# A change to a kernel

A Trainium2 kernel in raw Bass. Each change is traced through the code before it is run; then its result is given, and at the end why.

## The inputs

From the reference program:

~~~python
D_MODEL = 1024
BATCH = 1
SEQ = 1024
DEPTH = 1
DEC_BATCH = 8
DEC_SEQ = 16
PAST_LEN = 512
CHUNK = 64
H_RET = 8
RET_DK = 64
RET_DV = 64
RET_THETA = 10000.0
N_Q_HEADS = 8
N_KV_HEADS = 2
HEAD_DIM = 64
Q_PER_KV = N_Q_HEADS // N_KV_HEADS
WINDOW = 128
WIN_CHUNKS = WINDOW // CHUNK
ROPE_THETA = 500000.0
ROPE_DIM = HEAD_DIM // 4
MIX_WIDTH = H_RET * RET_DV + N_Q_HEADS * HEAD_DIM
IN_WIDTH = 2 * H_RET * RET_DK + 2 * H_RET * RET_DV + N_Q_HEADS * HEAD_DIM + 2 * N_KV_HEADS * HEAD_DIM
PEER_HEADS = 8
PEER_NKEYS = 128
PEER_EXPERTS = PEER_NKEYS * PEER_NKEYS
PEER_TOPK = 16
PEER_DKH = 128
PEER_BLOCK = 128
NORM_EPS = 1e-6
NEG_INF = -1e30
kernel_name = 'hybrid_retention_swa_peer_step'
_drawn_inputs = setup_inputs
def setup_inputs(seed: int = 0) -> dict:
    key = jax.random.key(seed)
    ks = jax.random.split(key, 16)
    def nrm(k, shape, scale):
        return jax.random.normal(k, shape, jnp.float32) * scale
    return {
        'x_prompt': nrm(ks[0], (BATCH, SEQ, D_MODEL), 1.0),
        'x_sample': nrm(ks[1], (DEC_BATCH, DEC_SEQ, D_MODEL), 1.0),
        'state_ret': nrm(ks[2], (DEPTH, DEC_BATCH, H_RET, RET_DK, RET_DV), 0.5),
        'cache_swa_k': nrm(ks[3], (DEPTH, DEC_BATCH, WINDOW, N_KV_HEADS, HEAD_DIM), 1.0),
        'cache_swa_v': nrm(ks[4], (DEPTH, DEC_BATCH, WINDOW, N_KV_HEADS, HEAD_DIM), 1.0),
        'norm_mix': 1.0 + nrm(ks[5], (DEPTH, D_MODEL), 0.02),
        'w_in': nrm(ks[6], (DEPTH, D_MODEL, IN_WIDTH), D_MODEL ** -0.5),
        'attn_sinks': nrm(ks[7], (DEPTH, N_Q_HEADS), 0.5),
        'w_out': nrm(ks[8], (DEPTH, MIX_WIDTH, D_MODEL), MIX_WIDTH ** -0.5),
        'norm_ffn': 1.0 + nrm(ks[9], (DEPTH, D_MODEL), 0.02),
        'peer_w_q': nrm(ks[10], (DEPTH, D_MODEL, PEER_HEADS * 2 * PEER_DKH), D_MODEL ** -0.5),
        'peer_keys': nrm(ks[11], (DEPTH, PEER_HEADS, 2, PEER_NKEYS, PEER_DKH), PEER_DKH ** -0.5),
        'peer_u': nrm(ks[12], (DEPTH, PEER_EXPERTS, D_MODEL), D_MODEL ** -0.5),
        'peer_v': nrm(ks[13], (DEPTH, PEER_EXPERTS, D_MODEL), 0.5),
        'norm_final': 1.0 + nrm(ks[14], (D_MODEL,), 0.02),
    }
def setup_inputs(seed=0):
    import zlib
    import numpy as np
    out = dict(_drawn_inputs(seed))
    spreads = {}
    factors = {'attn_sinks': 52.097, 'norm_final': 8.237}
    for name, (base, spread) in spreads.items():
        noise = np.random.default_rng([zlib.crc32(name.encode()), seed]).standard_normal(out[name].shape)
        drawn = base * np.exp(spread * noise) if base else spread * noise
        out[name] = __import__('jax').numpy.asarray(drawn.astype(out[name].dtype))
    for name, factor in factors.items():
        out[name] = (out[name] * factor).astype(out[name].dtype)
    return out
~~~

## The kernel

This version passes the check below. Parts that the changes do not touch are left out, as marked.

~~~python
from contextlib import ExitStack
import numpy as np
import concourse.bass as bass
from concourse import mybir
F32 = mybir.dt.float32
F32R = mybir.dt.float32r
U32 = mybir.dt.uint32
ALU = mybir.AluOpType
ACT = mybir.ActivationFunctionType
AX = mybir.AxisListType
P = 128
D = 1024
KC = D // P
SEQ = 1024
STREAMS = 8
DEC = 16
PAST = 512
PROMPT_TILES = SEQ // P
TILES = PROMPT_TILES + 1
SAMPLE = PROMPT_TILES
TOKENS = TILES * P
HEADS = 8
PAIRS = HEADS // 2
HD = 64
# ... lines 25 to 27 left out
IN_W = 2816
EPS = 1e-6
# ... lines 30 to 33 left out
LOWEST = -3.0e38
Z_Q, Z_K, Z_V, Z_G, Z_QA, Z_KA, Z_VA = 0, 512, 1024, 1536, 2048, 2560, 2688
BANK = 512
# ... lines 37 to 39 left out
TOPK = 16
CHOSEN = PEER_HEADS * TOPK
BLOCKS = 3
BT = TILES // BLOCKS
# ... lines 44 to 95 left out
class Chain:
    def __init__(self, eng, sem, base=0):
        self.eng, self.sem, self.base, self.n = eng, sem, base, 0
    def after(self, ins):
        self.n += 1
        ins.then_inc(self.sem, 1)
        self.eng.wait_ge(self.sem, self.base + self.n)
def stage_mix(nc, psum, dr):
    X, TAB, MODE, WIN, WOUT = dr["x"], dr["tile_tab"], dr["mode_tab"], dr["w_in"], dr["w_out"]
    with ExitStack() as ctx:
        def sb(name, shape, dt=F32):
            return ctx.enter_context(nc.sbuf_tensor(name + "_sb", shape, dt))
        def sem(name):
            return ctx.enter_context(nc.semaphore(name))
        w_in = sb("w_in", [P, KC * IN_W])
        w_inv = w_in[:, :].rearrange("p (k n) -> p k n", k=KC)
        w_out = sb("w_out", [P, KC, D])
        ident = sb("ident", [P, P])
        gain = sb("gain_mix", [P, D])
# ... lines 115 to 130 stand in the diff
        qaT = sb("qaT", [P, PAIRS, P])
        kaT = sb("kaT", [P, KV, 2, P])
        v_prev = sb("v_prev", [P, P])
        scT = sb("scT", [P, 2, PAIRS, P])
        S = sb("S", [P, PAIRS, P])
# ... lines 136 to 142 stand in the diff
        gsum = sb("gsum", [P, HEADS])
        gvar = sb("gvar", [P, HEADS])
        gstd = sb("gstd", [P, HEADS])
        grstd = sb("grstd", [P, HEADS])
        mx = sb("mx", [P, HEADS])
        nmx = sb("nmx", [P, HEADS])
        sk = sb("sk", [P, HEADS])
# ... lines 150 to 158 stand in the diff
        vc = over(2048, 1024).rearrange("p (b e) -> p b e", b=STREAMS)
        S0 = over(3072, 4096).rearrange("p (q b e) -> p q b e", q=PAIRS, b=STREAMS)
        qaTm = over(7168, 4096).rearrange("p (q b t) -> p q b t", q=PAIRS, b=STREAMS)
        qTdm = over(11264, 4096).rearrange("p (q b t) -> p q b t", q=PAIRS, b=STREAMS)
# ... lines 163 to 169 stand in the diff
        sample_loaded = sem("sample_loaded")
        x_loaded = sem("x_loaded")
        tab_loaded = sem("tab_loaded")
        ident_made = sem("ident_made")
        init_done = sem("init_done")
        act_step = sem("act_step")
        dve_step = sem("dve_step")
# ... lines 177 to 180 left out
        z_psum = sem("z_psum")
# ... lines 182 to 188 left out
        scT_ready = sem("scT_ready")
        o_psum = sem("o_psum")
        st_psum = sem("st_psum")
        S_ready = sem("S_ready")
        gvar_ready = sem("gvar_ready")
        gstd_ready = sem("gstd_ready")
        sw_psum = sem("sw_psum")
        mx_ready = sem("mx_ready")
        p_ready = sem("p_ready")
        ske_ready = sem("ske_ready")
        pT_psum = sem("pT_psum")
# ... lines 200 to 203 left out
        cat_ready = sem("cat_ready")
        catT_psum = sem("catT_psum")
        catT_ready = sem("catT_ready")
        y_psum = sem("y_psum")
        x1_ready = sem("x1_ready")
        x1_stored = sem("x1_stored")
        shifted = sem("shifted")
# ... lines 211 to 216 stand in the diff
            eng.memset(ident[:, :], 0.0).then_inc(ident_made, 1)
            eng.wait_ge(ident_made, 1)
            eng.affine_select(out=ident[:, :], in_=ident[:, :], compare_op=ALU.not_equal, fill=1.0, base=0,
                              pattern=[[-1, P]], channel_multiplier=1).then_inc(ident_made, 1)
            eng.memset(S[:, :, :], 0.0).then_inc(init_done, 1)
            eng.memset(kaT[:, :, :, :], 0.0).then_inc(init_done, 1)
            eng.memset(v_prev[:, :], 0.0).then_inc(init_done, 1)
            eng.wait_ge(z_psum, 6 * TILES)
# ... lines 225 to 230 left out
            eng.affine_select(out=bmask, in_=bmask, compare_op=ALU.is_ge, fill=0.0, base=0,
                              pattern=[[-DEC, STREAMS]], channel_multiplier=1).then_inc(zeroed, 1)
            eng.wait_ge(zeroed, 6)
            eng.affine_select(out=bmask, in_=bmask, compare_op=ALU.is_ge, fill=0.0, base=DEC - 1,
# ... lines 235 to 261 stand in the diff
            eng.wait_ge(zeroed, 5)
            for r in range(2):
                for q in range(PAIRS):
                    eng.dma_start(S0[64 * r:64 * r + 64, q, :, 64 * r:64 * r + 64], dr["s0"][r, :, q])\
                       .then_inc(sample_loaded, 16)
            eng.dma_start(vc, dr["vc"].rearrange("b w e -> w b e")).then_inc(sample_loaded, 16)
            eng.dma_start(dr["o_ks"][:, 0:WINDOW - DEC, :], dr["kc"][:, DEC:WINDOW, :]).then_inc(out_stored, 16)
            eng.dma_start(dr["o_vs"][:, 0:WINDOW - DEC, :], dr["vc"][:, DEC:WINDOW, :]).then_inc(out_stored, 16)
            eng.wait_ge(rota_ready, 2 * TILES)
            for b in range(STREAMS):
                eng.dma_start(dr["o_ks"][b, WINDOW - DEC:, :], zs[DEC * b:DEC * (b + 1), Z_KA:Z_VA])\
                   .then_inc(out_stored, 16)
                eng.dma_start(dr["o_vs"][b, WINDOW - DEC:, :], zs[DEC * b:DEC * (b + 1), Z_VA:IN_W])\
                   .then_inc(out_stored, 16)
            eng.wait_ge(S_ready, 8 * TILES)
            for r in range(2):
# ... lines 278 to 297 stand in the diff
                                        start=(k == 0), stop=(k == KC - 1))
                    mm.then_inc(z_psum, 1)
                eng.wait_ge(rot_ready, 2 * t + 2)
                for g in range(2):
# ... lines 302 to 307 left out
                for q in range(PAIRS):
                    mm = eng.transpose(bank(0)[:, q * P:(q + 1) * P], zs[:, Z_QA + q * P:Z_QA + (q + 1) * P],
                                       ident[:, :])
                mm.then_inc(qk_psum, 1)
                for g in range(KV):
# ... lines 313 to 318 stand in the diff
                        s = slice(64 * r, 64 * r + 64)
                        mm = eng.matmul(bank(2 + r)[:, q * P:(q + 1) * P], kT[s, q, :], qT[s, q, :],
                                        start=True, stop=True)
                mm.then_inc(sc_psum, 1)
                if sample:
                    eng.wait_ge(masked_ready, 2)
                    eng.wait_ge(sample_loaded, 16 * (3 + 2 * PAIRS))
                for r in range(2):
                    for q in range(PAIRS):
# ... lines 328 to 332 left out
                        else:
                            for b in range(STREAMS):
                                eng.matmul(out[:, 0:P], qaTm[s, q, b, :], kcT[s, q // 2, b, :],
                                           start=(b == 0), stop=(b == STREAMS - 1))
# ... lines 337 to 342 stand in the diff
                        mm = eng.matmul(bank(5)[:, q * P:(q + 1) * P], kd[:, q * P:(q + 1) * P],
                                        zs[:, Z_V + q * P:Z_V + (q + 1) * P], start=True, stop=True)
                    mm.then_inc(st_psum, 1)
                eng.wait_ge(scT_ready, t + 1)
# ... lines 347 to 353 stand in the diff
                    if not sample:
                        eng.matmul(out, qTd[:, q, :], S[:, q, :], start=True, stop=False)
                    else:
                        for b in range(STREAMS):
# ... lines 358 to 363 left out
                if sample:
                    eng.wait_ge(masked_ready, 3)
                    for hh in range(HEADS):
                        q = hh // 2
                        if hh >= 1:
                            eng.wait_ge(S_ready, 8 * t + hh)
# ... lines 370 to 382 stand in the diff
                    i, g = r * PAIRS + q, hh // 4
                    out = bank(0)[:, hh * HD:(hh + 1) * HD]
                    if not sample:
                        eng.matmul(out, pT[:, 0, i, :], v_prev[:, g * HD:(g + 1) * HD], start=True, stop=False)
                    else:
                        eng.wait_ge(pTm_ready, hh + 1)
                        for b in range(STREAMS):
                            mm = eng.matmul(out, pTm[:, hh % 2, b, :], vc[:, b, g * HD:(g + 1) * HD],
                                            start=(b == 0), stop=False)
                        mm.then_inc(pTm_used, 1)
# ... lines 393 to 430 stand in the diff
                    eng.wait_ge(qk_psum, 4 * t + i + 1)
                    eng.copy(dst[:, :, :].rearrange("p q t -> p (q t)"), psum[:, src * BANK:(src + 1) * BANK])\
                       .then_inc(qkT_ready, 1)
# ... lines 434 to 441 stand in the diff
                                   accum_out=den[:, i:i + 1]).then_inc(p_ready, 1)
                eng.activation(ske[:, :], sk[:, :], ACT.Exp).then_inc(ske_ready, 1)
                for c in range(2):
                    eng.wait_ge(pT_psum, 2 * t + c + 1)
# ... lines 446 to 469 stand in the diff
                    eng.wait_ge(mode_loaded, 32)
# ... lines 471 to 477 stand in the diff
                                              spread(tab[:, T_S + 32:T_S + 64], 1, 16), ALU.mult))
                eng.tensor_tensor(qk[:, :], qk[:, :], rot[:, :], ALU.add).then_inc(rot_ready, 1)
                eng.wait_ge(rot_ready, 2 * t + 1)
                eng.tensor_tensor(kd[:, :].rearrange("p (h e) -> p h e", e=HD), qk16[:, HEADS:, :],
                                  spread(mode[:, M_DK:M_DK + HEADS], 2, HD), ALU.mult).then_inc(rot_ready, 1)
# ... lines 483 to 488 left out
                eng.tensor_tensor(za[:, :, 0:16], rota[:, :, :], rotb[:, :, :], ALU.add).then_inc(rota_ready, 1)
# ... lines 490 to 497 left out
                else:
# ... lines 499 to 502 left out
                    for dst, src in ((qaTm, qaT), (qTdm, qTd)):
                        for q in range(PAIRS):
                            own = bass.AP(dst.tensor, dst.offset + q * STREAMS * P,
                                          [dst.ap[0], [P + DEC, STREAMS], [1, DEC]])
                            last = eng.tensor_copy(own, src[:, q, :].rearrange("p (b i) -> p b i", i=DEC))
                        last.then_inc(masked_ready, 1)
                    eng.wait_ge(zs_ready, 6 * t + 5)
                    for hh in range(HEADS):
                        last = eng.tensor_tensor(vm[:, hh], spread(zs[:, Z_V + hh * HD:Z_V + (hh + 1) * HD], 1, STREAMS),
                                                 spread(bmask, 2, HD), ALU.mult)
                    last.then_inc(masked_ready, 1)
                eng.wait_ge(sc_psum, t + 1)
                eng.tensor_tensor(scT[:, :, :, :].rearrange("p r q t -> p (r q t)"), psum[:, 2 * BANK:4 * BANK],
                                  mode[:, M_MASK:M_DQ], ALU.mult).then_inc(scT_ready, 1)
                eng.wait_ge(sw_psum, t + 1)
                for r, b in ((0, 6), (1, 0)):
                    last = eng.scalar_tensor_tensor(
                        out=sm[:, 4 * r:4 * r + 4, :],
                        in0=psum[:, b * BANK:(b + 2) * BANK].rearrange("p (q s) -> p q s", q=PAIRS),
                        scalar=HD ** -0.5, in1=spread(tab[:, T_MASK:T_COLS], 1, PAIRS), op0=ALU.mult, op1=ALU.add)
                chain.after(last)
                chain.after(eng.tensor_reduce(mx[:, :], sm[:, :, :], AX.X, ALU.max))
# ... lines 525 to 530 stand in the diff
                    for q in range(PAIRS):
                        for r in range(2):
                            s = slice(64 * r, 64 * r + 64)
                            at = 5 * BANK + q * P + r * HD
                            eng.scalar_tensor_tensor(out=S[s, q, s], in0=S[s, q, s], scalar=mode[s, M_G + q:M_G + q + 1],
                                                     in1=psum[s, at:at + HD], op0=ALU.mult, op1=ALU.add)\
                               .then_inc(S_ready, 1)
                else:
                    eng.wait_ge(o_psum, t + 1)
                    for hh in range(HEADS):
# ... lines 541 to 544 left out
                        eng.scalar_tensor_tensor(out=dst, in0=dst, scalar=mode[s, M_G + q:M_G + q + 1],
                                                 in1=psum[s, 5 * BANK:6 * BANK].rearrange("p (b e) -> p b e", e=HD), op0=ALU.mult, op1=ALU.add)\
                           .then_inc(S_ready, 1)
# ... lines 548 to 554 left out
                eng.tensor_reduce(gvar[:, :], dsq8, AX.X, ALU.add).then_inc(gvar_ready, 1)
                eng.wait_ge(gstd_ready, t + 1)
# ... lines 557 to 575 left out
                for r in range(2):
                    last = eng.tensor_tensor(
                        cat[:, 512:1024].rearrange("p (q r e) -> p q r e", r=2, e=HD)[:, :, r, :],
                        psum[:, 0:BANK].rearrange("p (q r e) -> p q r e", r=2, e=HD)[:, :, r, :],
                        spread(rden[:, 4 * r:4 * r + 4], 2, HD), ALU.mult)
                last.then_inc(cat_ready, 1)
# ... lines 582 to 596 stand in the diff
        self.column = column
    def hold(self):
        self.eng.tensor_copy(self.column[:, 0:1], self.column[:, 1:2])
    def after(self, ins):
        super().after(ins)
        self.hold()
def top16(eng, chain, values, spare, best, where, groups):
    for g in range(groups):
        last = eng.max(best[:, g, 0:8], values[:, g, :])
    chain.after(last)
    for g in range(groups):
        eng.max_index(where[:, g, 0:8], best[:, g, 0:8], values[:, g, :])
        last = eng.match_replace(spare[:, g, :], best[:, g, 0:8], values[:, g, :], LOWEST)
    chain.after(last)
    for g in range(groups):
        last = eng.max(best[:, g, 8:16], spare[:, g, :])
    chain.after(last)
    for g in range(groups):
        last = eng.max_index(where[:, g, 8:16], best[:, g, 8:16], spare[:, g, :])
    chain.after(last)
def stage_route(nc, psum, dr, chosenT):
    with ExitStack() as ctx:
        def sb(name, shape, dt=F32):
            return ctx.enter_context(nc.sbuf_tensor("r_" + name, shape, dt))
        def sem(name):
            return ctx.enter_context(nc.semaphore("r_" + name))
        w_q = sb("w_q", [P, KC, SIDES * P])
        keys = sb("keys", [P, SIDES, NKEYS])
        gain = sb("gain", [P, D])
        ident = sb("ident", [P, P])
        xt = sb("xt", [P, D])
        h = sb("h", [P, D])
        hT = sb("hT", [P, KC, P])
# ... lines 630 to 640 left out
        iota = sb("iota", [P, TOPK])
# ... lines 642 to 645 left out
        ss = sb("ss", [P, 1])
        std = sb("std", [P, 1])
        rstd = sb("rstd", [P, 1])
        held = sb("held", [P, 2])
# ... lines 650 to 652 left out
        held_made = sem("held_made")
        x_loaded = sem("x_loaded")
        act_step = sem("act_step")
        dve_step = sem("dve_step")
# ... lines 657 to 660 left out
        hT_stored = sem("hT_stored")
# ... lines 662 to 665 left out
        s_used = sem("s_used")
        sc_ready = sem("sc_ready")
        e_ready = sem("e_ready")
# ... lines 669 to 673 left out
        def _(eng):
            eng.memset(ident[:, :], 0.0).then_inc(made, 1)
# ... lines 676 to 681 left out
        def _(eng):
            def load(t):
                eng.dma_start(xt[:, :], dr["x1"][t]).then_inc(x_loaded, 16)
            eng.dma_start(gain[:, :], dr["norm_ffn"].partition_broadcast(P)).then_inc(gain_loaded, 16)
            load(0)
            with eng.Fori(0, TILES - 1) as t:
# ... lines 688 to 690 left out
                eng.dma_start(dr["h2T"][t], hT[:, :, :]).then_inc(hT_stored, 16)
            eng.wait_ge(hT_ready, TILES)
            eng.dma_start(dr["h2T"][TILES - 1], hT[:, :, :]).then_inc(hT_stored, 16)
            eng.wait_ge(hT_stored, 16 * TILES)
        @block.tensor
        def _(eng):
            def front(t, first=False):
                eng.wait_ge(h_ready, t + 1)
                eng.wait_ge(s_ready, t * 4)
                for k in range(KC):
                    mm = eng.transpose(psum[:, k * P:(k + 1) * P], h[:, k * P:(k + 1) * P], ident[:, :])
                mm.then_inc(hT_psum, 1)
                eng.wait_ge(hT_ready, t + 1)
                if not first:
                    eng.wait_ge(chosenT_ready, t - 1)
                for g in range(4):
                    for i in range(4):
                        at = 4 * g + i
                        out = psum[:, (2 + g) * BANK + i * P:(2 + g) * BANK + (i + 1) * P]
                        for k in range(KC):
                            mm = eng.matmul(out, w_q[:, k, at * P:(at + 1) * P], hT[:, k, :],
                                            start=(k == 0), stop=(k == KC - 1))
                    mm.then_inc(q_psum, 1)
                for g in range(4):
                    eng.wait_ge(qT_ready, 4 * t + g + 1)
                    for i in range(4):
                        at = 4 * g + i
                        b = (6, 7, 0, 1)[g]
                        mm = eng.matmul(psum[:, b * BANK + i * P:b * BANK + (i + 1) * P], qT[:, at, :],
                                        keys[:, at, :], start=True, stop=True)
                    mm.then_inc(s_psum, 1)
# ... lines 722 to 729 left out
            with eng.Fori(1, TILES) as t:
                front(t)
                back(t - 1)
# ... lines 733 to 770 stand in the diff
            STEPS = 20
            def front(t, base):
                eng.wait_ge(std_ready, t + 1)
                Chain(eng, dve_step, base).after(eng.reciprocal(rstd[:, :], std[:, :]))
                eng.scalar_tensor_tensor(out=h[:, :], in0=xt[:, :], scalar=rstd[:, 0:1], in1=gain[:, :],
                                         op0=ALU.mult, op1=ALU.mult).then_inc(h_ready, 1)
            def back(t, base):
# ... lines 778 to 784 left out
                eng.tensor_copy(wheref[:, :, :], where[:, :, :]).then_inc(s_used, 1)
# ... lines 786 to 789 left out
                chain = Chain(eng, dve_step, base + search.n)
                eng.tensor_tensor(e[:, :, :], sc[:, :, :], sc[:, :, 0:1].to_broadcast([P, PEER_HEADS, TOPK]),
                                  ALU.subtract).then_inc(sc_ready, 1)
# ... lines 793 to 804 left out
                eng.wait_ge(e_ready, t + 1)
# ... lines 806 to 812 left out
            eng.memset(held[:, :], 0.0).then_inc(held_made, 1)
            eng.wait_ge(held_made, 1)
# ... lines 815 to 819 left out
def stage_gates(nc, psum, dr, chosenT):
    GROUP = 8
    ON_POOL, ON_ACT = 3, 3
    with ExitStack() as ctx:
        def sb(name, shape, dt=F32):
            return ctx.enter_context(nc.sbuf_tensor("g_" + name, shape, dt))
        def sem(name):
            return ctx.enter_context(nc.semaphore("g_" + name))
# ... lines 828 to 837 stand in the diff
        grid_psum = sem("grid_psum")
        grid_ready = sem("grid_ready")
        grid_stored = [sem(f"grid_stored{i}") for i in range(2)]
        GROUPS = P // GROUP
        block = ctx.enter_context(nc.Block())
        @block.gpsimd
        def _(eng):
# ... lines 845 to 856 stand in the diff
            with eng.Fori(1, TILES * GROUPS // 2) as m:
                group(m * 2, 0, False)
                group(m * 2 + 1, 1, False)
        @block.vector
        def _(eng):
# ... lines 862 to 867 stand in the diff
                for n in range(GROUP):
                    at = g * GROUP + n
                    last = eng.tensor_scalar(rows[i][:, n, :], iota[:, :], chosenT[:, 0, bass.ds(at, 1)],
                                             chosenT[:, 2, bass.ds(at, 1)], ALU.is_equal, ALU.mult)
                last.then_inc(onehot_ready, 1)
# ... lines 873 to 879 left out
        def _(eng):
            def group(g, i, first):
# ... lines 882 to 889 left out
                mm.then_inc(grid_psum, 1)
# ... lines 891 to 896 left out
        def _(eng):
            def onehots(g, i):
                for n in range(ON_ACT):
                    at = g * GROUP + ON_POOL + n
                    last = eng.activation(dist[:, i, n, :], iota[:, :], ACT.Abs, bias=chosenT[:, 1, bass.ds(at, 1)],
                                          scale=-1.0)
                last.then_inc(dist_ready, 1)
# ... lines 904 to 906 left out
            def group(t, g, i, slot, onward=True):
                eng.wait_ge(grid_psum, t * GROUPS + g + 1)
# ... lines 909 to 913 left out
            def tile(t, slot, last=False):
                with eng.Fori(0, GROUPS // 2 - last) as m:
                    group(t, m * 2, 0, slot)
                    group(t, m * 2 + 1, 1, slot)
                if last:
                    group(t, GROUPS - 2, 0, slot, False)
                    group(t, GROUPS - 1, 1, slot, False)
# ... lines 921 to 929 left out
            eng.wait_ge(grid_stored[0], 16 * (TILES // 2))
            tile(TILES - 1, 0, True)
        @block.sync
        def _(eng):
# ... lines 934 to 940 left out
            eng.wait_ge(grid_stored[0], 16 * (TILES // 2 + 1))
            eng.wait_ge(grid_stored[1], 16 * (TILES // 2))
def stage_experts(nc, psum, dr):
    COLS = NKEYS
    with ExitStack() as ctx:
        def sb(name, shape, dt=F32):
            return ctx.enter_context(nc.sbuf_tensor("e_" + name, shape, dt))
        def sem(name):
            return ctx.enter_context(nc.semaphore("e_" + name))
        gain = sb("gain", [P, D])
# ... lines 951 to 964 left out
        x1 = sb("x1", [P, BT, D])
        sq = sb("sq", [P, BT, D])
        y = sb("y", [P, BT, D])
        ss = sb("ss", [P, BT])
        std = sb("std", [P, BT])
        rstd = sb("rstd", [P, BT])
# ... lines 971 to 983 left out
        dve_step = sem("dve_step")
# ... lines 985 to 1004 left out
        def _(eng):
# ... lines 1006 to 1024 left out
            def tail(b):
                src = dr["x1"][bass.ds(b * BT, BT)].rearrange("t p n -> p t n")
                dst = dr["y"][bass.ds(b * BT, BT)].rearrange("t p n -> p t n")
                eng.dma_start(x1[:, :, :], src).then_inc(x1_loaded, 16)
                eng.wait_ge(y_ready, BT * b + BT)
                eng.dma_start(dst, y[:, :, :]).then_inc(y_stored, 16)
            eng.dma_start(gain[:, :], dr["norm_final"].partition_broadcast(P)).then_inc(gain_loaded, 16)
# ... lines 1032 to 1046 left out
        def _(eng):
# ... lines 1048 to 1083 left out
        def _(eng):
# ... lines 1085 to 1116 left out
        def _(eng):
# ... lines 1118 to 1163 left out
def program(nc, dr, stages="mrge"):
    with ExitStack() as ctx:
        psum = ctx.enter_context(nc.psum_tensor("psum", [P, 8 * BANK], F32))[:, :]
        if "m" in stages:
            stage_mix(nc, psum, dr)
        if "r" in stages:
            chosenT = ctx.enter_context(nc.sbuf_tensor("chosenT_sb", [P, 3, TOKENS], F32))[:, :, :]
            stage_route(nc, psum, dr, chosenT)
            if "chosenT" in dr:
                with nc.semaphore("dbg") as dbg, nc.Block() as block:
                    @block.sync
                    def _(eng):
# ... lines 1176 to 1218 left out
def build(nc, arrays, stages="mrge", show=()):
    dr = {}
    for name, a in arrays.items():
        dr[name] = nc.dram_tensor(name, a.shape, mybir.dt.from_np(a.dtype), kind="ExternalInput").ap()
    for name, shape in OUTPUTS.items():
        dr[name] = nc.dram_tensor(name, shape, F32, kind="ExternalOutput").ap()
    for name, shape in SCRATCH.items():
        dr[name] = nc.dram_tensor(name, shape, F32, kind="ExternalOutput" if name in show else "Internal").ap()
    if "chosenT" in show:
        dr["chosenT"] = nc.dram_tensor("chosenT", (P, 3, TOKENS), F32, kind="ExternalOutput").ap()
# ... lines 1229 to 1248 left out
~~~

## The check

Each version is built for the chip and then run in the instruction-level simulator with its race detector on. The run must end, and the outputs must be finite and agree with the reference within bounds. A version can fail by a data race, a semaphore race, a deadlock, NaN or inf, wrong values, a read of memory that it has not written, or a refusal by the build. The simulator fills memory that was never written with NaN and refuses most reads of bytes that still belong to an earlier tile.

## Change 1, to the kernel above

~~~diff
--- before.py
+++ after.py
@@ -115,16 +115,13 @@
         sinks = sb("sinks", [P, HEADS])
         mode = sb("mode", [P, M_COLS])
         tab = sb("tab", [P, T_COLS])
-        xt = sb("xt", [P, D])
+        XSLOTS = 3
+        xt = sb("xt", [P, XSLOTS * D])
         h = sb("h", [P, D])
         hT = sb("hT", [P, KC, P])
         zs = sb("zs", [P, IN_W])
-        qk = sb("qk", [P, 1024])
-        rot = sb("rot", [P, 1024])
         kd = sb("kd", [P, 512])
         kad = sb("kad", [P, KV, 2, HD])
-        rota = sb("rota", [P, 10, 16])
-        rotb = sb("rotb", [P, 10, 16])
         qT = sb("qT", [P, PAIRS, P])
         qTd = sb("qTd", [P, PAIRS, P])
         kT = sb("kT", [P, PAIRS, P])
@@ -136,7 +133,7 @@
         sm = sb("sm", [P, HEADS, 2 * P])
         pT = sb("pT", [P, 2, HEADS, P])
         cat = sb("cat", [P, D])
-        catT = hT
+        catT = sb("catT", [P, KC, P])
         ss = sb("ss", [P, 1])
         std = sb("std", [P, 1])
         rstd = sb("rstd", [P, 1])
@@ -150,9 +147,16 @@
         ske = sb("ske", [P, HEADS])
         den = sb("den", [P, HEADS])
         rden = sb("rden", [P, HEADS])
-        dev = h[:, 0:512]
-        dsq = h[:, 512:1024]
-        x1t = rot
+        sm_flat = sm[:, :, :].rearrange("p h s -> p (h s)")
+        rot = sm_flat[:, 0:1024]
+        rota = sm_flat[:, 1024:1184].rearrange("p (h e) -> p h e", e=16)
+        rotb = sm_flat[:, 1184:1344].rearrange("p (h e) -> p h e", e=16)
+        qk = pT[:, 0, :, :].rearrange("p h t -> p (h t)")
+        scT_flat = scT[:, :, :, :].rearrange("p r q t -> p (r q t)")
+        dev = scT_flat[:, 0:512]
+        dsq = scT_flat[:, 512:1024]
+        def x_slot(t):
+            return xt[:, bass.ds(t % XSLOTS * D, D)]
         def over(at, n):
             return w_in[:, at:at + n]
         kcT = over(0, 2048).rearrange("p (k b w) -> p k b w", k=KV, b=STREAMS)
@@ -163,7 +167,7 @@
         vm = over(15360, 4096).rearrange("p (h b e) -> p h b e", h=HEADS, b=STREAMS)
         pTm = over(19456, 2048).rearrange("p (s b t) -> p s b t", s=2, b=STREAMS)
         bmask = over(21504, STREAMS)
-        weights_loaded = sem("weights_loaded")
+        w_in_loaded = [sem(f"w_in_loaded{n}") for n in range(6)]
         w_out_loaded = sem("w_out_loaded")
         const_loaded = sem("const_loaded")
         mode_loaded = sem("mode_loaded")
@@ -211,6 +215,8 @@
         masked_ready = sem("masked_ready")
         zeroed = sem("zeroed")
         out_stored = sem("out_stored")
+        prompt_stored = sem("prompt_stored")
+        Z_ORDER = ((0, 1), (1, 2), (4, 3), (5, 5), (2, 4), (3, 0))
         block = ctx.enter_context(nc.Block())
         @block.gpsimd
         def _(eng):
@@ -235,27 +241,45 @@
                               pattern=[[DEC, STREAMS]], channel_multiplier=-1).then_inc(zeroed, 1)
         @block.sync
         def _(eng):
-            def tile_in(t):
-                eng.wait_ge(x1_ready, t)
-                eng.dma_start(xt[:, :], X[t]).then_inc(x_loaded, 16)
+            def x_in(t):
+                eng.dma_start(x_slot(t), X[t]).then_inc(x_loaded, 16)
+            def tab_in(t):
                 eng.dma_start(tab[:, :], TAB[t]).then_inc(tab_loaded, 16)
-            def tile_out(t):
+            def x1_out(t):
+                out = dr["x1"][t]
+                x1 = x_slot(t)
                 eng.wait_ge(x1_ready, t + 1)
-                eng.dma_start(dr["x1"][t], x1t[:, :]).then_inc(x1_stored, 16)
+                eng.dma_start(out, x1).then_inc(x1_stored, 16)
+            def turn(t, more=True):
+                table = TAB[t + 1]
+                eng.wait_ge(mx_ready, t + 1)
+                eng.dma_start(tab[:, :], table).then_inc(tab_loaded, 16)
+                x1_out(t - 1)
+                if more:
+                    x_new = X[t + 2]
+                    into = x_slot(t + 2)
+                    eng.wait_ge(x1_stored, 16 * t)
+                    eng.dma_start(into, x_new).then_inc(x_loaded, 16)
+            x_in(0)
+            tab_in(0)
             eng.dma_start(gain[:, :], dr["norm_mix"].partition_broadcast(P)).then_inc(const_loaded, 16)
             eng.dma_start(sinks[:, :], dr["sinks"].partition_broadcast(P)).then_inc(const_loaded, 16)
             eng.dma_start(mode[:, :], MODE[0]).then_inc(mode_loaded, 16)
-            with eng.Fori(0, PROMPT_TILES) as t:
-                tile_in(t)
-                tile_out(t)
-            eng.dma_start(dr["o_kp"], zs[:, Z_KA:Z_VA]).then_inc(out_stored, 16)
-            eng.dma_start(dr["o_vp"], zs[:, Z_VA:IN_W]).then_inc(out_stored, 16)
+            for t in (1, 2):
+                eng.wait_ge(x_loaded, 16 * t)
+                x_in(t)
+            eng.wait_ge(mx_ready, 1)
+            tab_in(1)
+            with eng.Fori(1, PROMPT_TILES - 1) as t:
+                turn(t)
+            turn(PROMPT_TILES - 1, False)
+            eng.wait_ge(S_ready, 8 * PROMPT_TILES)
+            eng.dma_start(dr["o_kp"], zs[:, Z_KA:Z_VA]).then_inc(prompt_stored, 16)
+            eng.dma_start(dr["o_vp"], zs[:, Z_VA:IN_W]).then_inc(prompt_stored, 16)
             for r in range(2):
                 eng.dma_start(dr["o_sp"].rearrange("(q r) d e -> r d q e", r=2)[r],
-                              S[64 * r:64 * r + 64, :, 64 * r:64 * r + 64]).then_inc(out_stored, 16)
+                              S[64 * r:64 * r + 64, :, 64 * r:64 * r + 64]).then_inc(prompt_stored, 16)
             eng.dma_start(mode[:, :], MODE[1]).then_inc(mode_loaded, 16)
-            eng.wait_ge(out_stored, 64)
-            tile_in(SAMPLE)
             eng.wait_ge(z_psum, 6 * TILES)
             for r in range(2):
                 eng.dma_start(kcT[64 * r:64 * r + 64], dr["kcT"]).then_inc(sample_loaded, 16)
@@ -278,20 +302,43 @@
                 for q in range(PAIRS):
                     eng.dma_start(dr["o_ss"][r, :, q], S0[64 * r:64 * r + 64, q, :, 64 * r:64 * r + 64])\
                        .then_inc(out_stored, 16)
-            tile_out(SAMPLE)
+            x1_out(SAMPLE - 1)
+            x1_out(SAMPLE)
             eng.wait_ge(x1_stored, 16 * TILES)
-            eng.wait_ge(out_stored, 16 * (4 + 2 + 2 * STREAMS + 2 * PAIRS))
+            eng.wait_ge(prompt_stored, 64)
+            eng.wait_ge(out_stored, 16 * (2 + 2 * STREAMS + 2 * PAIRS))
         @block.tensor
         def _(eng):
             def bank(b, n=1):
                 return psum[:, b * BANK:(b + n) * BANK]
-            def tile(t, sample):
+            def h_transposed(t):
                 eng.wait_ge(h_ready, t + 1)
                 for k in range(KC):
                     mm = eng.transpose(bank(6, 2)[:, k * P:(k + 1) * P], h[:, k * P:(k + 1) * P], ident[:, :])
                 mm.then_inc(hT_psum, 1)
+            def cat_transposed(t):
+                eng.wait_ge(cat_ready, t + 1)
+                for k in range(KC):
+                    mm = eng.transpose(bank(4, 2)[:, k * P:(k + 1) * P], cat[:, k * P:(k + 1) * P], ident[:, :])
+                mm.then_inc(catT_psum, 1)
+            def out_product(t):
+                eng.wait_ge(catT_ready, t + 1)
+                for n in range(2):
+                    for k in range(KC):
+                        mm = eng.matmul(bank(4 + n), catT[:, k, :], w_out[:, k, n * BANK:(n + 1) * BANK],
+                                        start=(k == 0), stop=(k == KC - 1))
+                mm.then_inc(y_psum, 1)
+            def turn(t, first=False, second=False, sample=False):
                 eng.wait_ge(hT_ready, t + 1)
-                for b, n in enumerate((0, 1, 4, 5, 2, 3)):
+                for i, (n, b) in enumerate(Z_ORDER):
+                    if first:
+                        eng.wait_ge(w_in_loaded[n], 16)
+                    elif b == 5:
+                        eng.wait_ge(S_ready, 8 * t)
+                    elif b == 4:
+                        eng.wait_ge(gvar_ready, t)
+                    elif b == 0:
+                        eng.wait_ge(cat_ready, t)
                     w = min(BANK, IN_W - n * BANK)
                     for k in range(KC):
                         mm = eng.matmul(bank(b)[:, 0:w], hT[:, k, :], w_inv[:, k, n * BANK:n * BANK + w],
@@ -313,6 +360,8 @@
                     mm = eng.transpose(bank(1)[:, g * P:(g + 1) * P],
                                        kad[:, g, :, :].rearrange("p c e -> p (c e)"), ident[:, :])
                 mm.then_inc(qk_psum, 1)
+                if not first:
+                    cat_transposed(t - 1)
                 eng.wait_ge(qkT_ready, 4 * t + 4)
                 for r in range(2):
                     for q in range(PAIRS):
@@ -337,6 +386,20 @@
                             mm = eng.matmul(out[:, P:2 * P], qaT[s, q, :], kaT[s, q // 2, 1, :],
                                             start=True, stop=True)
                 mm.then_inc(sw_psum, 1)
+                if not first:
+                    if second:
+                        eng.wait_ge(w_out_loaded, 16)
+                    out_product(t - 1)
+                eng.wait_ge(scT_ready, t + 1)
+                for c in range(2):
+                    for i in range(HEADS):
+                        if c == 0:
+                            eng.wait_ge(p_ready, 8 * t + i + 1)
+                        mm = eng.transpose(bank((2, 6)[c], 2)[:, i * P:(i + 1) * P],
+                                           sm[:, i, c * P:(c + 1) * P], ident[:, :])
+                    mm.then_inc(pT_psum, 1)
+                if not first:
+                    eng.wait_ge(x1_ready, t)
                 eng.wait_ge(rot_ready, 2 * t + 2)
                 if not sample:
                     for q in range(PAIRS):
@@ -347,7 +410,7 @@
                 eng.wait_ge(qTd_ready, t + 1)
                 if sample:
                     eng.wait_ge(masked_ready, 2)
-                else:
+                elif not first:
                     eng.wait_ge(S_ready, 8 * t)
                 for q in range(PAIRS):
                     out = bank(4)[:, q * P:(q + 1) * P]
@@ -370,13 +433,6 @@
                         eng.matmul(bank(5), kd[:, q * P:(q + 1) * P],
                                    vm[:, hh].rearrange("p b e -> p (b e)"), start=True, stop=True)\
                            .then_inc(st_psum, 1)
-                for c in range(2):
-                    for i in range(HEADS):
-                        if c == 0:
-                            eng.wait_ge(p_ready, 8 * t + i + 1)
-                        mm = eng.transpose(bank((2, 6)[c], 2)[:, i * P:(i + 1) * P],
-                                           sm[:, i, c * P:(c + 1) * P], ident[:, :])
-                    mm.then_inc(pT_psum, 1)
                 eng.wait_ge(pT_ready, 2 * t + 2)
                 for hh in range(HEADS):
                     q, r = hh // 2, hh % 2
@@ -393,38 +449,41 @@
                     mm = eng.matmul(out, pT[:, 1, i, :], zs[:, Z_VA + g * HD:Z_VA + (g + 1) * HD],
                                     start=False, stop=True)
                 mm.then_inc(oa_psum, 1)
-                eng.wait_ge(cat_ready, t + 1)
-                for k in range(KC):
-                    mm = eng.transpose(bank(4, 2)[:, k * P:(k + 1) * P], cat[:, k * P:(k + 1) * P], ident[:, :])
-                mm.then_inc(catT_psum, 1)
-                eng.wait_ge(catT_ready, t + 1)
-                for n in range(2):
-                    for k in range(KC):
-                        mm = eng.matmul(bank(2 + n), catT[:, k, :], w_out[:, k, n * BANK:(n + 1) * BANK],
-                                        start=(k == 0), stop=(k == KC - 1))
-                mm.then_inc(y_psum, 1)
+                if not sample:
+                    h_transposed(t + 1)
             eng.wait_ge(ident_made, 2)
             eng.wait_ge(init_done, 3)
-            eng.wait_ge(weights_loaded, 16)
-            eng.wait_ge(w_out_loaded, 16)
-            with eng.Fori(0, PROMPT_TILES) as t:
-                tile(t, False)
-            tile(SAMPLE, True)
+            h_transposed(0)
+            turn(0, first=True)
+            turn(1, second=True)
+            with eng.Fori(2, PROMPT_TILES) as t:
+                turn(t)
+            turn(SAMPLE, sample=True)
+            cat_transposed(SAMPLE)
+            out_product(SAMPLE)
         @block.scalar
         def _(eng):
-            def tile(t, sample):
+            def mean_square(t):
+                x = x_slot(t)
                 eng.wait_ge(x_loaded, 16 * t + 16)
-                chain = Chain(eng, act_step, t)
-                chain.after(eng.activation(cat[:, :], xt[:, :], ACT.Square, accum_out=ss[:, :]))
+                Chain(eng, act_step, t).after(eng.activation(cat[:, :], x, ACT.Square, accum_out=ss[:, :]))
                 eng.activation(std[:, :], ss[:, :], ACT.Sqrt, bias=EPS, scale=1.0 / D).then_inc(std_ready, 1)
+            def hT_copy(t):
                 eng.wait_ge(hT_psum, t + 1)
                 eng.copy(hT[:, :, :].rearrange("p k t -> p (k t)"), psum[:, 6 * BANK:8 * BANK])\
                    .then_inc(hT_ready, 1)
-                for b, n in enumerate((0, 1, 4, 5, 2, 3)):
+            def catT_copy(t):
+                eng.wait_ge(catT_psum, t + 1)
+                eng.copy(catT[:, :, :].rearrange("p k t -> p (k t)"), psum[:, 4 * BANK:6 * BANK])\
+                   .then_inc(catT_ready, 1)
+            def turn(t, first=False, sample=False):
+                for i, (n, b) in enumerate(Z_ORDER):
                     w = min(BANK, IN_W - n * BANK)
-                    eng.wait_ge(z_psum, 6 * t + b + 1)
-                    if b == 3:
+                    eng.wait_ge(z_psum, 6 * t + i + 1)
+                    if n == 5 and not first:
                         eng.wait_ge(shifted, t)
+                    if sample and n == 4:
+                        eng.wait_ge(prompt_stored, 64)
                     eng.activation(zs[:, n * BANK:n * BANK + w], psum[:, b * BANK:b * BANK + w],
                                    ACT.Silu if n == 3 else ACT.Copy).then_inc(zs_ready, 1)
                 for i, (src, dst) in enumerate(((6, qT), (7, kT), (0, qaT))):
@@ -434,8 +493,10 @@
                 eng.wait_ge(qk_psum, 4 * t + 4)
                 eng.copy(kaT[:, :, 1, :], psum[:, BANK:BANK + 256].rearrange("p (g t) -> p g t", g=KV))\
                    .then_inc(qkT_ready, 1)
-                eng.wait_ge(gvar_ready, t + 1)
-                eng.activation(gstd[:, :], gvar[:, :], ACT.Sqrt, bias=EPS, scale=1.0 / HD).then_inc(gstd_ready, 1)
+                if not first:
+                    catT_copy(t - 1)
+                if not sample:
+                    mean_square(t + 1)
                 eng.wait_ge(mx_ready, t + 1)
                 for i in range(HEADS):
                     eng.activation(sm[:, i, :], sm[:, i, :], ACT.Exp, bias=nmx[:, i:i + 1],
@@ -446,24 +507,36 @@
                     src = (2, 6)[c]
                     eng.copy(pT[:, c, :, :].rearrange("p h t -> p (h t)"), psum[:, src * BANK:(src + 2) * BANK])\
                        .then_inc(pT_ready, 1)
-                eng.wait_ge(catT_psum, t + 1)
-                eng.copy(catT[:, :, :].rearrange("p k t -> p (k t)"), psum[:, 4 * BANK:6 * BANK])\
-                   .then_inc(catT_ready, 1)
-            eng.dma_start(w_inv, WIN.rearrange("(k p) n -> p k n", p=P)).then_inc(weights_loaded, 16)
+                if not sample:
+                    hT_copy(t + 1)
+                eng.wait_ge(gvar_ready, t + 1)
+                eng.activation(gstd[:, :], gvar[:, :], ACT.Sqrt, bias=EPS, scale=1.0 / HD).then_inc(gstd_ready, 1)
+            for n, _ in Z_ORDER:
+                cols = slice(n * BANK, min((n + 1) * BANK, IN_W))
+                eng.dma_start(w_inv[:, :, cols], WIN.rearrange("(k p) n -> p k n", p=P)[:, :, cols])\
+                   .then_inc(w_in_loaded[n], 16)
             eng.dma_start(w_out[:, :, :], WOUT.rearrange("(k p) n -> p k n", p=P)).then_inc(w_out_loaded, 16)
             eng.wait_ge(init_done, 3)
-            with eng.Fori(0, PROMPT_TILES) as t:
-                tile(t, False)
-            tile(SAMPLE, True)
+            mean_square(0)
+            hT_copy(0)
+            turn(0, first=True)
+            with eng.Fori(1, PROMPT_TILES) as t:
+                turn(t)
+            turn(SAMPLE, sample=True)
+            catT_copy(SAMPLE)
         @block.vector
         def _(eng):
             STEPS = 14
-            def tile(t, sample):
-                chain = Chain(eng, dve_step, STEPS * t)
+            def norm(t, chain):
                 eng.wait_ge(std_ready, t + 1)
                 chain.after(eng.reciprocal(rstd[:, :], std[:, :]))
-                eng.scalar_tensor_tensor(out=h[:, :], in0=xt[:, :], scalar=rstd[:, 0:1], in1=gain[:, :],
+                eng.scalar_tensor_tensor(out=h[:, :], in0=x_slot(t), scalar=rstd[:, 0:1], in1=gain[:, :],
                                          op0=ALU.mult, op1=ALU.mult).then_inc(h_ready, 1)
+            def residual(t):
+                eng.wait_ge(y_psum, t + 1)
+                eng.tensor_tensor(x_slot(t), x_slot(t), psum[:, 4 * BANK:6 * BANK], ALU.add).then_inc(x1_ready, 1)
+            def turn(t, first=False, sample=False):
+                chain = Chain(eng, dve_step, STEPS * t + 1)
                 eng.wait_ge(tab_loaded, 16 * t + 16)
                 eng.wait_ge(zs_ready, 6 * t + 2)
                 if sample:
@@ -471,7 +544,6 @@
                 z16 = zs[:, 0:1024].rearrange("p (h e) -> p h e", e=HD)
                 qk16 = qk[:, :].rearrange("p (h e) -> p h e", e=HD)
                 rot16 = rot[:, :].rearrange("p (h e) -> p h e", e=HD)
-                eng.wait_ge(x1_stored, 16 * t)
                 eng.tensor_tensor(qk16, z16, spread(tab[:, T_C:T_C + HD], 1, 16), ALU.mult)
                 eng.tensor_tensor(rot16[:, :, 0:32], z16[:, :, 32:64], spread(tab[:, T_S:T_S + 32], 1, 16), ALU.mult)
                 chain.after(eng.tensor_tensor(rot16[:, :, 32:64], z16[:, :, 0:32],
@@ -525,6 +597,10 @@
                 chain.after(eng.tensor_tensor(mx[:, :], mx[:, :], sinks[:, :], ALU.max))
                 eng.tensor_tensor(sk[:, :], sinks[:, :], mx[:, :], ALU.subtract)
                 eng.tensor_scalar(nmx[:, :], mx[:, :], -1.0, None, ALU.mult).then_inc(mx_ready, 1)
+                if not first:
+                    residual(t - 1)
+                if not sample:
+                    norm(t + 1, chain)
                 if not sample:
                     eng.wait_ge(st_psum, t + 1)
                     eng.wait_ge(o_psum, t + 1)
@@ -582,15 +658,16 @@
                 if not sample:
                     eng.tensor_copy(kaT[:, :, 0, :], kaT[:, :, 1, :])
                     eng.tensor_copy(v_prev[:, :], zs[:, Z_VA:IN_W]).then_inc(shifted, 1)
-                eng.wait_ge(y_psum, t + 1)
-                eng.tensor_tensor(x1t[:, :], xt[:, :], psum[:, 2 * BANK:4 * BANK], ALU.add).then_inc(x1_ready, 1)
-                assert chain.n == STEPS, chain.n
+                assert chain.n == STEPS - sample
             eng.wait_ge(const_loaded, 32)
             eng.wait_ge(mode_loaded, 16)
             eng.wait_ge(init_done, 3)
-            with eng.Fori(0, PROMPT_TILES) as t:
-                tile(t, False)
-            tile(SAMPLE, True)
+            norm(0, Chain(eng, dve_step))
+            turn(0, first=True)
+            with eng.Fori(1, PROMPT_TILES) as t:
+                turn(t)
+            turn(SAMPLE, sample=True)
+            residual(SAMPLE)
 class SearchChain(Chain):
     def __init__(self, eng, sem, base, column):
         super().__init__(eng, sem, base)
@@ -733,38 +810,42 @@
             back(TILES - 1)
         @block.scalar
         def _(eng):
-            def front(t):
+            def front(t, first):
                 chain = Chain(eng, act_step, t)
                 eng.wait_ge(x_loaded, 16 * t + 16)
                 chain.after(eng.activation(qT[:, 0:KC, :].rearrange("p k t -> p (k t)"), xt[:, :], ACT.Square,
                                            accum_out=ss[:, :]))
                 eng.activation(std[:, :], ss[:, :], ACT.Sqrt, bias=EPS, scale=1.0 / D).then_inc(std_ready, 1)
                 eng.wait_ge(hT_psum, t + 1)
-                eng.wait_ge(hT_stored, 16 * t)
+                if not first:
+                    eng.wait_ge(hT_stored, 16 * t)
                 eng.copy(hT[:, :, :].rearrange("p k t -> p (k t)"), psum[:, 0:2 * BANK]).then_inc(hT_ready, 1)
                 for g in range(4):
                     eng.wait_ge(q_psum, 4 * t + g + 1)
                     eng.copy(qT[:, 4 * g:4 * g + 4, :].rearrange("p s t -> p (s t)"),
                              psum[:, (2 + g) * BANK:(3 + g) * BANK]).then_inc(qT_ready, 1)
-                eng.wait_ge(s_used, t)
+                if not first:
+                    eng.wait_ge(sc_ready, t)
+                    eng.activation(e[:, :, :], e[:, :, :], ACT.Exp).then_inc(e_ready, 1)
+                    eng.wait_ge(s_used, t)
                 for g in range(4):
                     b = (6, 7, 0, 1)[g]
                     eng.wait_ge(s_psum, 4 * t + g + 1)
                     eng.copy(s[:, 4 * g:4 * g + 4, :].rearrange("p s t -> p (s t)"),
                              psum[:, b * BANK:(b + 1) * BANK]).then_inc(s_ready, 1)
             def back(t):
-                eng.wait_ge(sc_ready, t + 1)
-                eng.activation(e[:, :, :], e[:, :, :], ACT.Exp).then_inc(e_ready, 1)
                 eng.wait_ge(chosen_psum, t + 1)
                 eng.copy(chosenT[:, :, bass.ds(t * P, P)],
                          psum[:, 2 * BANK:2 * BANK + 3 * P].rearrange("p (c t) -> p c t", c=3))\
                    .then_inc(chosenT_ready, 1)
             eng.dma_start(w_q[:, :, :], dr["w_q"].rearrange("(k p) n -> p k n", p=P)).then_inc(w_loaded, 16)
             eng.dma_start(keys[:, :, :], dr["keysT"]).then_inc(w_loaded, 16)
-            front(0)
+            front(0, True)
             with eng.Fori(1, TILES) as t:
-                front(t)
+                front(t, False)
                 back(t - 1)
+            eng.wait_ge(sc_ready, TILES)
+            eng.activation(e[:, :, :], e[:, :, :], ACT.Exp).then_inc(e_ready, 1)
             back(TILES - 1)
         @block.vector
         def _(eng):
@@ -828,10 +909,14 @@
         iota = sb("iota", [P, P])
         rows = [sb(f"rows{i}", [P, GROUP, P]) for i in range(2)]
         cols = [sb(f"cols{i}", [P, GROUP, P]) for i in range(2)]
+        held = sb("held", [P, 4])
+        pool_cols = sb("pool_cols", [P, 2, ON_POOL])
         dist = sb("dist", [P, 2, ON_ACT, P])
         grid = sb("grid", [P, 2, NKEYS, P])
         made = sem("made")
         onehot_ready = sem("onehot_ready")
+        held_made = sem("held_made")
+        pool_cols_chosen = sem("pool_cols_chosen")
         pool_cols_ready = sem("pool_cols_ready")
         dist_ready = sem("dist_ready")
         act_cols_ready = sem("act_cols_ready")
@@ -845,12 +930,13 @@
             eng.iota(iota[:, :], pattern=[[1, P]], base=0, channel_multiplier=0,
                      allow_small_or_imprecise_dtypes=True).then_inc(made, 1)
             eng.wait_ge(made, 1)
+            eng.memset(held[:, :], 0.0).then_inc(held_made, 1)
+            eng.wait_ge(held_made, 1)
             def group(g, i, first):
-                if not first:
-                    eng.wait_ge(grid_psum, g - 1)
+                eng.wait_ge(pool_cols_chosen, g + 1)
+                eng.tensor_tensor(held[:, i:i + 1], held[:, 2:3], held[:, 3:4], ALU.add)
                 for n in range(ON_POOL):
-                    last = eng.tensor_scalar(cols[i][:, n, :], iota[:, :], chosenT[:, 1, bass.ds(g * GROUP + n, 1)],
-                                             None, ALU.is_equal)
+                    last = eng.tensor_scalar(cols[i][:, n, :], iota[:, :], pool_cols[:, i, n:n + 1], None, ALU.is_equal)
                 last.then_inc(pool_cols_ready, 1)
             group(0, 0, True)
             group(1, 1, True)
@@ -862,6 +948,8 @@
             def group(g, i, first):
                 if not first:
                     eng.wait_ge(grid_psum, g - 1)
+                eng.tensor_copy(pool_cols[:, i, :], chosenT[:, 1, bass.ds(g * GROUP, ON_POOL)])\
+                   .then_inc(pool_cols_chosen, 1)
                 for n in range(ON_POOL + ON_ACT, GROUP):
                     eng.tensor_scalar(cols[i][:, n, :], iota[:, :], chosenT[:, 1, bass.ds(g * GROUP + n, 1)], None,
                                       ALU.is_equal)
~~~

### Trace

1. The hunks in order.
 - SBUF: `xt` becomes three slots. `qk`/`rot`/`rota`/`rotb` become views of `pT`/`sm`, `dev`/`dsq` become views of `scT`, and `catT` gets its own tensor.
 - Semaphores: `w_in_loaded[6]` and `prompt_stored` are new.
 - Sync: new prologue, `turn`, and tail.
 - Tensor: `Z_ORDER` gives z new banks. The `cat` transposes and the output product move one turn later, the product into banks 4 and 5. The `pT` transposes move earlier.
 - Scalar: `mean_square(t+1)` and `hT_copy(t+1)` are pipelined, and `gstd` moves later.
 - Vector: `norm` and `residual` are split off.
 - Route: Exp moves into `front`.
 - Gates: `held`, `pool_cols` and `pool_cols_chosen` are new.

2. SBUF space. `w_in` 90112, `w_out` 32768, `ident`+`gain` 4608, `xt` 12288, `h`+`hT` 8192, `zs` 11264, `kd`+`kad` 3072, `qT`/`qTd`/`kT`/`qaT` 8192, `kaT`+`v_prev` 2560, `scT`+`S` 6144, `sm`+`pT` 16384, and `cat`+`catT` 8192 sum to 203776 bytes. Small tensors add about 450. Growth over the old version is 8192 + 4096 - 9472 = 2816 bytes. The Trainium skill's SBUF page puts usable space near 208 KiB, 212992 bytes. That leaves about 8700 for `mode` and `tab`, whose full widths are left out. `mode` holds at least 1024 mask columns and `tab` at least 384, so the sum cannot be finished, and nothing printed overflows.

3. Do the aliases hold? `qk` at turn t overwrites `pT[:,0]` of t-1. Its reader is the attention product, which increments `oa_psum`, and vector consumed that product when building `cat`. `rot` overwrites `sm`, whose transposes precede the same product. `sm` is rewritten after vector has used `rot`. `dev` overwrites `scT` after `o_psum`, past PE's read. These close.

4. `cat` as scratch: `mean_square(t+1)` follows `catT_copy(t-1)`, which waited for `catT_psum`. Vector writes the next `cat` after `norm(t+1)` waited for `std_ready`. That closes too. `h` is rewritten by `norm(t+1)` after z(t), which needed the transposed h(t).

5. Chain counts: `norm(0)` uses step 1. Turn t starts at 14t+1 and makes 13 steps of its own plus one in `norm(t+1)`, ending at 14t+15, the next base. The sample turn makes 13, as asserted.

6. PSUM across turns. z into bank 5 waits `S_ready` 8t, bank 4 waits `gvar_ready` t, and bank 0 waits `cat_ready` t. Banks 1, 2 and 3 follow PE's waits on `p_ready` and `pT_ready`. The `pT` transposes into banks 2 and 3 wait for `scT_ready` t+1. The o and state products in banks 4 and 5 wait for `x1_ready` t.

7. PSUM within a turn. z chunk n=3 now sits in bank 0 and is copied by scalar as `zs_ready` 6t+6. PE then writes bank 0 with `qaT` transposes. Chunk n=2 in bank 4 is copied as 6t+5, and `cat_transposed(t-1)` writes bank 4 before PE waits for `qkT_ready` 4t+4. Does something order the copies first? The printed `rot_ready` 2t+2 rests on vector's wait for `zs_ready` 6t+2 only. PE's lines between the qk transposes and bank 0 are left out, as are vector's just before `rota`. A wait may stand there, so this remains a possible data race, not an established one.

8. Sync prologue on `x_loaded`: X[0] is issued, then 16 is awaited before X[1], and 32 before X[2]. The first two targets are each met by exactly one load. X[2] should bring the count to 48, which `mean_square(2)` awaits in scalar turn 1.

9. Sync `turn(1)`: it waits `mx_ready` 2, issues the table load, waits `x1_ready` 1, stores, waits `x1_stored` 16, then issues X[3] on `x_loaded`. Does any of these imply that X[2] has landed?
 - `mx_ready` 2 comes from vector after scores, which need `qkT_ready` 8. Scalar posts that before `mean_square(2)`.
 - `x1_ready` 1 comes from `residual(0)`, which needs `y_psum` 1, hence `catT_ready` 1. Scalar's `catT_copy(0)` stands before `mean_square(2)`. In vector, `residual(0)` stands before `norm(2)`.
 - PE runs `out_product(0)` before any `p_ready` wait of turn 1, so turn 1's Exp, which follows `mean_square(2)`, is not an ancestor.
 - `x1_stored` 16 is the count of the slot 0 store, which sync issues after X[2].
 None of them rests on the wait for `x_loaded` 48.

10. A middle trip, t=4: X[5] was issued in `turn(3)` and should give 96. X[6] is issued after `mx_ready` 5, `x1_ready` 4 and `x1_stored` 64. The newest load whose `x_loaded` wait they rest on is X[4], through `norm(4)` in vector turn 3 (count 80). Again sync issues the new load without a wait on `x_loaded`. The last issuing trip is t=6, with X[8].

11. The Trainium skill's DMA page says each engine's completion adds separately, completion is not FIFO per issuing engine, and two in-flight DMAs sharing a semaphore can satisfy a wait before the earlier has landed. So `x_loaded` 48 can be met by increments of X[2] mixed with those of X[3] if both are in flight. Distinct slots would not help then, because the reader's slot would be the unproved one. In `turn(1)` sync has no `x_loaded` wait, unlike the prologue.

12. Other DMA counts. `tab_loaded` for t+1 is issued after `mx_ready` t+1, which needed table t. `x1_stored` is awaited each looping turn, and at the end only in total. `prompt_stored` has four stores and a wait for the full 64. Each `w_in_loaded[n]` has one load. `zs` n=4 in the sample waits for `prompt_stored`, and MODE[1] follows `S_ready` 64. These close.

13. Route: in turn t scalar waits `sc_ready` t, posted by back(t-1), whose scores were copied in the previous scalar front. `s_used` precedes it, and no cycle is visible. Gates: `pool_cols` is rewritten after `grid_psum` g-1, which implies the slot's Pool work is done. Pool waits for `pool_cols_chosen` g+1 and `held` is set first. These close.

14. Weighing: the missing `x_loaded` wait follows wholly from printed lines and starts in `turn(1)`, when X[3] is issued. The bank 0 and bank 4 question depends on lines left out. Aliases, chains and cycles closed. The forecast is a semaphore race on `x_loaded`, with a PSUM data race as the alternative. A pass would need the checker to treat same-queue loads as ordered.

Verdict before the run: it fails with a semaphore race (chance of passing: 30 in 100).

### Result

The version passed the check.

## Why change 1 passed

A near version failed with a semaphore race:

~~~text
SemaphoreRace: SP (I-155) increments semaphore 152:out_stored from 64 to 80 and is not ordered after Activation (I-1304)'s wait for it >= 64, which can be met by SP (I-137) (incremented it to 16), SP (I-138) (incremented it to 32), SP (I-139) (incremented it to 48), SP (I-140) (incremented it to 64) and also by SP (I-138) (incremented it to 32), SP (I-139) (incremented it to 48), SP (I-140) (incremented it to 64) and this update: on hardware the wait may pass after either.
~~~

From that version to this one:

~~~diff
--- before.py
+++ after.py
@@ -216,4 +216,5 @@
         zeroed = sem("zeroed")
         out_stored = sem("out_stored")
+        prompt_stored = sem("prompt_stored")
         Z_ORDER = ((0, 1), (1, 2), (4, 3), (5, 5), (2, 4), (3, 0))
         block = ctx.enter_context(nc.Block())
@@ -274,9 +275,9 @@
             turn(PROMPT_TILES - 1, False)
             eng.wait_ge(S_ready, 8 * PROMPT_TILES)
-            eng.dma_start(dr["o_kp"], zs[:, Z_KA:Z_VA]).then_inc(out_stored, 16)
-            eng.dma_start(dr["o_vp"], zs[:, Z_VA:IN_W]).then_inc(out_stored, 16)
+            eng.dma_start(dr["o_kp"], zs[:, Z_KA:Z_VA]).then_inc(prompt_stored, 16)
+            eng.dma_start(dr["o_vp"], zs[:, Z_VA:IN_W]).then_inc(prompt_stored, 16)
             for r in range(2):
                 eng.dma_start(dr["o_sp"].rearrange("(q r) d e -> r d q e", r=2)[r],
-                              S[64 * r:64 * r + 64, :, 64 * r:64 * r + 64]).then_inc(out_stored, 16)
+                              S[64 * r:64 * r + 64, :, 64 * r:64 * r + 64]).then_inc(prompt_stored, 16)
             eng.dma_start(mode[:, :], MODE[1]).then_inc(mode_loaded, 16)
             eng.wait_ge(z_psum, 6 * TILES)
@@ -305,5 +306,6 @@
             x1_out(SAMPLE)
             eng.wait_ge(x1_stored, 16 * TILES)
-            eng.wait_ge(out_stored, 16 * (4 + 2 + 2 * STREAMS + 2 * PAIRS))
+            eng.wait_ge(prompt_stored, 64)
+            eng.wait_ge(out_stored, 16 * (2 + 2 * STREAMS + 2 * PAIRS))
         @block.tensor
         def _(eng):
@@ -482,5 +484,5 @@
                         eng.wait_ge(shifted, t)
                     if sample and n == 4:
-                        eng.wait_ge(out_stored, 64)
+                        eng.wait_ge(prompt_stored, 64)
                     eng.activation(zs[:, n * BANK:n * BANK + w], psum[:, b * BANK:b * BANK + w],
                                    ACT.Silu if n == 3 else ACT.Copy).then_inc(zs_ready, 1)
~~~

The place the near run pins is the scalar wait before the sample tile's `n == 4` copy. The next copy, `n == 5`, overwrites the `zs` columns that the `o_kp` and `o_vp` stores read. In the near version that wait was `eng.wait_ge(out_stored, 64)`, and later sync DMAs also raised `out_stored`. Sync's `eng.wait_ge(z_psum, 6 * TILES)` depends on PE, not on this scalar wait or on the completion of the four prompt stores. So I-155, likely the first later store, could replace I-137's increment.

Here the four prompt stores alone raise `prompt_stored`, to exactly 64, so 64 means all four. The final totals agree: 64, and 16 * (2 + 16 + 8) = 416 on `out_stored`.

The rule is the message's, and the Trainium skill's DMA page agrees: a count that more than one set of the DMAs in flight can meet does not say which landed.

`x_loaded` has a similar shape. In the printed code nothing orders `eng.dma_start(into, x_new)` for X[3] after the scalar wait for 48, but sync first waits for `x1_stored` 16, whose store it issued behind X[2] on the same queue. The checker reported nothing: by the Trainium skill's DMA page each engine's increment lands only after every earlier write from that engine, and both copies move 128 partitions over 16 engines, so `x1_stored` 16 covers X[2] and its increments. The pass does not show that this is safe on a chip (not run).

The trace in hindsight. Steps 9 to 11 turned an unproved order on `x_loaded` into a forecast that the check would fail. Their ordering argument did not follow what the wait for `x1_stored` shows about the x load issued before that store, and the run reported no race. The printed code of `turn`, with the DMA page, shows why.

Step 14 said a pass would need the checker "to treat same-queue loads as ordered". That is false as an explanation: the near message counts an increment from SP I-155 against earlier ones from SP.

Step 12 closed with "`prompt_stored` has four stores and a wait for the full 64". It never asked which later DMAs run while scalar waits, nor which `zs` columns the wait protects, and it left `out_stored` uncounted. The printed semaphore names would have shown that no later DMA touches `prompt_stored`.

Step 7's question about banks 0 and 4 produced no failure in this run.

To carry over. When a pipelining change makes another engine wait for a group of DMA stores, list every DMA that raises that semaphore and check that each one outside the group is ordered after the wait or after the increments that the wait counts. A clean check of a similar shared count does not establish its order on the chip.
